# A change to a kernel

A Trainium2 kernel in raw Bass. Each change is traced through the code before it is run; then its result is given, and at the end why.

## The inputs

From the reference program:

~~~python
D_MODEL = 1024
BATCH = 1
SEQ = 512
DEPTH = 2
N_META = 16
MLA_HEADS = 8
Q_LORA = 384
KV_LORA = 256
QK_NOPE = 64
QK_ROPE = 32
V_HEAD = 64
ROPE_THETA = 10000.0
Q_BLOCK = 128
HG_HEADS = 4
HG_KDIM = 128
HG_VDIM = 128
HG_CHUNK = 64
D_FF = 2816
EPS = 1e-6
NEG_BIG = -1e30
F_MIN = 1e-20
MLA_WIDTH = MLA_HEADS * V_HEAD
HG_FWIDTH = HG_HEADS * HG_KDIM
HG_WIDTH = HG_HEADS * HG_VDIM
IN_SPLITS = (Q_LORA, KV_LORA, QK_ROPE, HG_FWIDTH, HG_FWIDTH, HG_WIDTH, HG_WIDTH, D_MODEL, D_MODEL)
D_IN = sum(IN_SPLITS)
DEPTH_2 = 1
SSM_WIDTH = D_MODEL // 2
SSM_GROUP = 16
SSM_GROUPS = SSM_WIDTH // SSM_GROUP
SSM_STATE = 64
N_HEADS = 8
HEAD_DIM = 64
ATTN_WIDTH = N_HEADS * HEAD_DIM
KV_DIM = HEAD_DIM
IDX_HEADS = 4
IDX_DIM = 64
INDEX_TOPK = 256
N_BRANCH = 2
D_FF_2 = -(-8 * D_MODEL // (3 * 256)) * 256
RMS_EPS = 1e-6
DT_MIN = 1e-3
DT_MAX = 1e-1
IN_SIZES = (SSM_WIDTH, ATTN_WIDTH, KV_DIM, KV_DIM, IDX_HEADS * IDX_DIM, IDX_DIM, IDX_HEADS, N_BRANCH * D_MODEL)
def setup_inputs(seed=0):
    out = dict(first_inputs(seed))
    for name, value in second_inputs(seed + 1).items():
        if name != "x":
            out[name + "_2"] = value
    return out
def setup_inputs(seed=0):
    import zlib
    import numpy as np
    out = dict(_drawn_inputs(seed))
    spreads = {}
    factors = {'ffn1_norm': 3.308,
     'mix_norm': 3.058,
     'q_norm': 8.0,
     'kv_norm': 8.0,
     'hg_lb_raw': 2.827,
     'hg_norm': 4.759,
     'ffn2_norm': 3.972,
     'norm1_g_2': 4.723,
     'A_re_2': 64.0,
     'A_im_2': 36.392,
     'log_dt_2': 36.976,
     'B_re_2': 51.296,
     'B_im_2': 51.168,
     'C_re_2': 51.352,
     'C_im_2': 51.816,
     'b_glu_2': 44.317,
     'q_norm_g_2': 8.0,
     'k_norm_g_2': 8.0,
     'idx_k_norm_g_2': 7.672,
     'norm2_g_2': 3.569}
    for name, (base, spread) in spreads.items():
        noise = np.random.default_rng([zlib.crc32(name.encode()), seed]).standard_normal(out[name].shape)
        drawn = base * np.exp(spread * noise) if base else spread * noise
        out[name] = __import__('jax').numpy.asarray(drawn.astype(out[name].dtype))
    for name, factor in factors.items():
        out[name] = (out[name] * factor).astype(out[name].dtype)
    return out
~~~

## The kernel

This version passes the check below. Parts that the changes do not touch are left out, as marked.

~~~python
from contextlib import ExitStack
import itertools
import numpy as np
import concourse.bass as bass
from concourse import mybir
F32 = mybir.dt.float32
F32R = mybir.dt.float32r
I32 = mybir.dt.int32
ALU = mybir.AluOpType
ACT = mybir.ActivationFunctionType
AX = mybir.AxisListType.X
P = 128
# ... lines 13 to 23 left out
HG = 4
# ... lines 25 to 31 left out
NEG = -1e30
TAKEN = -3e38
# ... lines 34 to 78 left out
C_PH = C_KIDX + CH + 1
# ... lines 80 to 100 left out
def build(nc, a, out):
    with ExitStack() as ctx:
        place = [16512]
        def at(name, shape, dt=F32, offset=None):
# ... lines 105 to 133 left out
        nmx = at("nmx", [P, 48])
        rsum = at("rsum", [P, 2, 8])
# ... lines 136 to 170 left out
        S = {n: ctx.enter_context(nc.semaphore(n)) for n in ("apart warm s5v_in gate_sig gates_in split_hi split_done gemm_done evacuated norm_act x_ready ss_done rms_done rstd_ok "
# ... lines 172 to 177 left out
                  "sq_act sq_ok n2_sq n2_ss n2_rms n2_inv n2_done f_var vm_done vm_copied pool_step coef_ok rel_done is_done rel_used negm_ok rq_ok stored").split()}
# ... lines 179 to 247 left out
        negq = [negr[:, 64 * i * (i + 1):64 * (i + 1) * (i + 2)] for i in range(4)]
# ... lines 249 to 284 left out
            def ends(self, n, slot):
                return self.done[n][slot]
        class PlanHG(Plan):
            def __init__(self, steps, pattern, whole, silu, sig, f):
                self.silu, self.sig, self.f = silu, sig, f
                super().__init__(steps, lambda n: (KD, sum(pattern(n))) if n in whole else pattern(n), [(U_HG + q, KD) for q in range(16)])
        PLANS = (PlanHG(40, lambda n: ((0, 3), (0, 3), (0, 2))[n % 3] if n < 39 else (0, 0), (0, 24, 33), 23, 32, 34),
                 PlanHG(32, lambda n: (0, 4) if n < 26 else (0, 0), (0, 16, 24), 15, 23, 25))
        GATE_AT = (0, 1, 5, 7, 9, 11, 13, 15, 17, 19, 21, 23, 25, 29, 31, 33)
        OUT_AT = (3,) + GATE_AT[2:] + (35,)
        def real(l):
            return (N_META, SEQ) if l == DEPTH - 1 else (0, T1)
        IN2 = (10, 11, 12, 9, 8, 0, 1, 2, 3, 4, 5, 6, 7)
        KI, VW, K2, U0, Q0 = 2, 3, 4, 5, 9
        EARLY = 2
        LATE = EARLY + 7
        MORE2 = [(U_GATE2 + g, KD) for g in range(LATE, 16)] + [(U_GLU + j, 4) for j in range(4)] + [(U_PROJ2 + m, 4) for m in range(KD - 2)]
        GELU_AT, GLU_AT, HT_AT = 9, 13, 20
        def slices2(n):
            if n == 0:
                return 8, 3
            if n < 8:
                return 2, 2
            if n < 10:
                return 2, 1
            if n == 10:
                return 6, 3
            if n == 11:
                return 2, 1
            if n < 17:
                return 2, 1
            if n < 20:
                return 1, 0
            return (1, 1) if n < 30 else (1 if n == 30 else 0, 0)
        pbuf = [tmp[:, i * T1:(i + 1) * T1] for i in range(2)]
        ptbuf = [tmp[:, 2 * T1 + i * 640:2 * T1 + (i + 1) * 640].rearrange("p (c t) -> p c t", c=5) for i in range(2)]
        osb = tmp[:, 2336:2848]
        class Attn:
            def __init__(self, tt, name, sets, first=0):
                self.tt, self.first, self.groups = tt, first, len(tt) - first
                self.n = self.groups * HEADS
                self.sets = sets
                self.sem = {}
                self.meta = tt[0][1] < 128
                for s in "s_done max_done p_done pt_done pt_copied pv_done osb_ok mt_done mt_copied pm_done".split():
                    self.sem[s] = ctx.enter_context(nc.semaphore(f"{name}_{s}"))
                self.chunks = []
                for step in range(self.n):
                    i = first + step // HEADS
                    self.chunks.append([c for c in range(i + 1) if tt[c][1] == 128 or i == 0])
            def at(self, n):
                return self.first + n // HEADS, n % HEADS
            def score(self, n):
                return self.sets[n % 2]
            def turned(self, n, x, rows, sz):
                return bank[2][0:rows, x * 128:x * 128 + sz]
            def last(self, n):
                i, h = self.at(n)
                return self.meta and i > 0 and h == HEADS - 1
            def shared(self, n):
                return self.score(n)[:, 1, 384:512]
        vmeta, pmeta, tmeta = rstd2, ybuf[:, 0:256], ybuf[:, 256:512]
        at1 = [Attn(TT1, f"mla{l}", (aux45, pair[1]), int(l == DEPTH - 1)) for l in range(DEPTH)]
        PLAN2 = Plan(32, slices2, MORE2)
        at2 = Attn(TT2, "dsa", (aux45[:, 0:1, :], aux45[:, 1:2, :]))
        def rounds_until(A, n):
            return n + 1 + sum(1 for i in range(A.groups) if HEADS * i + HEADS + 1 < n)
        def mask1(i, c0, c1):
            return 0, 0, None
        def mask2(i, c0, c1):
            return 0, c1 - c0, negq[i]
        block = ctx.enter_context(nc.Block())
        @block.sync
        def _(sp):
            def load(l, k, src, kt, i=0):
                sp.wait_ge(S["gemm_done"], U(l, k, i) + 1)
                apart(sp)
                sp.dma_start(raw[:, k % SPL, 0:kt * P].rearrange("p (k m) -> p k m", k=kt), src).then_inc(raw_loaded[k % SPL], 16)
            def cols(w, l, k0, kt, c0):
                if l is None:
                    v = w[k0 * P:(k0 + kt) * P, :].rearrange("(k p) m -> p k m", p=P)
                    return v[:, :, bass.ds(c0, P)]
                v = w[:, k0 * P:(k0 + kt) * P, :].rearrange("l (k p) m -> l p k m", p=P)
                return v[bass.ds(l, 1), :, :, bass.ds(c0, P)].rearrange("l p k m -> (l p) k m")
            def ffn(l, ub, gate, up, down, up0):
                f0, k = 0, ub
                for nf in SEGS:
                    with sp.Fori(0, nf // 2) as i:
                        for j in range(2):
                            f, kj = f0 + j, k + 2 * j
                            load(l, kj, cols(gate, l, 0, KD, f * P + i * (2 * P)), KD, i)
                            load(l, kj + 1, cols(up, l, 0, KD, up0 + f * P + i * (2 * P)), KD, i)
                    k += 2 * nf
                    with sp.Fori(0, KD // 4) as i:
                        for j in range(4):
                            load(l, k + j, cols(down, l, f0, nf, j * P + i * (4 * P)), nf, i)
                    k += KD
                    f0 += nf
            def ffn_w(l, ub, gate, up, down, up0, hold=False):
                for j in range(PLAIN):
                    load(l, ub + 2 * j, cols(gate, l, 0, KD, j * P), KD)
                    if hold and j == 0:
                        sp.wait_ge(h_in[3], 16)
                    load(l, ub + 2 * j + 1, cols(up, l, 0, KD, up0 + j * P), KD)
                for g in range(1, 4):
                    k = ub + W_FIRST + 16 * (g - 1)
                    with sp.Fori(0, 4) as i:
                        load(l, k, cols(up, l, 0, KD, up0 + BLOCK * g * P + i * P), KD, i)
                        load(l, k + 1, cols(gate, l, 0, KD, BLOCK * g * P + i * P), KD, i)
                        for j in range(2):
                            load(l, k + 2 + j, cols(down, l, BLOCK * (g - 1), BLOCK, j * P + i * (2 * P)), BLOCK, i)
                for t, k, ms in singles():
                    load(l, ub + k, cols(up, l, 0, KD, up0 + (PLAIN + t) * P), KD)
                    load(l, ub + k + 1, cols(gate, l, 0, KD, (PLAIN + t) * P), KD)
                    for j, m in enumerate(ms):
                        load(l, ub + k + 2 + j, cols(down, l, 3 * BLOCK, BLOCK, m * P), BLOCK)
                k = ub + W_END
                with sp.Fori(0, KD // 4) as i:
                    for j in range(4):
                        load(l, k + j, cols(down, l, 4 * BLOCK, W_TAIL, j * P + i * (4 * P)), W_TAIL, i)
            def tiles(l, ub, w, n, kt, c0=0):
                with sp.Fori(0, n // 4) as i:
                    for j in range(4):
                        load(l, ub + j, cols(w, l, 0, kt, c0 + j * P + i * (4 * P)), kt, i)
            for l in range(DEPTH):
                ffn_w(l, U_F1, a["ffn1_w_gu"], a["ffn1_w_gu"], a["ffn1_w_down"], DFF, l == 0)
                for j in range(KQ + KKV):
                    load(l, U_C + j, cols(a["w_in"], l, 0, KD, j * P), KD)
                load(l, U_C + 5, cols(a["w_kpe"], l, 0, KD, 0), KD)
                for j in range(6):
                    load(l, U_UQ + j, cols(a["w_uq"], l, 0, KQ, j * P), KQ)
                for j in range(8):
                    load(l, U_UKV + j, cols(a["w_ukv"], l, 0, KKV, (j // 2 + j % 2 * 4) * P), KKV)
                h0 = QLORA + KVLORA + ROPE
                for n, sec in enumerate((0, 3, 1, 2)):
                    for j in range(4):
                        load(l, U_HG + 4 * n + j, cols(a["w_in"], l, 0, KD, h0 + sec * 512 + j * P), KD)
                tiles(l, U_GATE, a["w_in"], 2 * KD, KD, h0 + 2048)
                tiles(l, U_PROJ, a["w_proj_attn"], KD, 4)
                tiles(l, U_PROJ + KD, a["w_proj_rec"], KD, 4)
                tiles(l, U_WO, a["w_out"], KD, KD)
# ... lines 426 to 435 left out
        def _(pool):
# ... lines 437 to 497 left out
            def tables(b):
                if b == 0:
                    pool.wait_ge(S["coef_ok"], 1)
                for tab, na, nb, xr, xi, kn in ((WW[b % 2], 0, 1, Dr, Di, CH), (EE[b % 2], 2, 3, Cr, Ci, CH + 1)):
                    if b >= 2:
                        pool.wait_ge(S["mk_done" if kn == CH else "y_done"], b - 1)
                    for g0, n in ((0, 8),) if kn == CH else ((0, 4), (4, 4)):
# ... lines 505 to 513 left out
                        add = nc.gpsimd.tensor_tensor(part, part, t, ALU.add)
                        if g0 + n == 8:
                            add.then_inc(S["tab_ok"], 1)
                            tabs[0] += 1
                            pool.wait_ge(S["tab_ok"], tabs[0])
                        else:
                            pstep(add)
# ... lines 521 to 550 left out
        def _(pe):
# ... lines 552 to 662 left out
            def ffn_w(l, ub, fi, x0, T, nrm, fs):
                th = T // 2
                for j in range(2 * PLAIN):
                    gemm(l, ub + j, KD, (xh, xl), th,
                         ready=(lambda kk: (S["x_ready"], x0 + kk + 1)) if j == 0 else None,
                         sums=((norm_sum, (nrm, T)),) if j == 0 else None)
                n0 = W_PAIRS * fs
                def block(g):
                    o = tiles_of(g)
                    return (ah[:, o:o + BLOCK, :], al[:, o:o + BLOCK, :]), fi * FT + BLOCK * (g + 1)
                for g in range(1, 4):
                    with pe.Fori(0, 4) as i:
                        turn(l, ub + W_FIRST + 16 * (g - 1), n0 + 4 * (g - 1) + i, i, fs, th, *block(g - 1))
                for t, k, ms in singles():
                    turn(l, ub + k, n0 + t, 0, fs, th, *block(3), len(ms), own_pair(t, ub))
                k = ub + W_END
                for part in (range(W_TAIL - 1), (W_TAIL - 1,)):
                    for j in range(2):
                        for kk in part:
                            if j == 0:
                                pe.wait_ge(S["a_ready"], fi * FT + 4 * BLOCK + kk + 1)
                            gemm(l, k + j, W_TAIL, (ah, al), th, part=(kk,))
                for j in range(2, KD):
                    gemm(l, k + j, W_TAIL, (ah, al), th)
            def ffn(l, ub, fi, x0, T, nrm):
                th = T // 2
                k, f0 = ub, 0
                for g, nf in enumerate(SEGS):
                    peel = 0
                    if g == 0:
                        peel = 1
                        for j in range(4 * peel):
                            gemm(l, k + j, KD, (xh, xl), th,
                                 ready=(lambda kk: (S["x_ready"], x0 + kk + 1)) if j == 0 else None,
                                 sums=((norm_sum, (nrm, T)),) if j == 0 else None)
                    with pe.Fori(0, nf // 2 - peel) as i:
                        for j in range(4):
                            gemm(l, k + 4 * peel + j, KD, (xh, xl), th, i)
                    k += 2 * nf
                    with pe.Fori(0, KD // 4) as i:
                        for j in range(4):
                            gemm(l, k + j, nf, (ah, al), th, i,
                                 ready=(lambda kk, f0=f0: (S["a_ready"], fi * FT + f0 + kk + 1)) if j == 0 else None)
                    k += KD
                    f0 += nf
            def proj(l, ub, y, th, yr, t0=0):
                with pe.Fori(0, KD // 4) as i:
                    for j in range(4):
                        gemm(l, ub + j, 4, y, th, i, ready=(lambda kk: (S["yo_ready"], yr + kk + 1)) if j == 0 else None, t0=t0)
            def wo(l, ub, th, m0):
                for part in (range(KD - 1), (KD - 1,)):
                    for j in range(2):
                        for kk in part:
                            if j == 0:
                                pe.wait_ge(S["m_ready"], m0 + kk + 1)
                            gemm(l, ub + j, KD, (mh, ml), th, part=(kk,))
                for j in range(2, KD):
                    gemm(l, ub + j, KD, (mh, ml), th)
            def attention(A, lhs_q, rhs_k, v_of, mask_of, between=None, after=None, tail=None):
                tt, sm = A.tt, A.sem
                ctr = {"r": 0}
                def scores(n):
                    i, h = A.at(n)
                    st, sz = tt[i]
                    K = st + sz
                    wide = K > 512
                    if n >= 2:
                        pe.wait_ge(sm["p_done"], n - 1)
                        if A.last(n - 2):
                            pe.wait_ge(sm["mt_copied"], A.at(n - 2)[0])
                    if h == 0 and A is at2:
                        pe.wait_ge(S["negm_ok"], i + 1)
                    to = A.score(n)
                    parts = [(to[:, 0, :], 0, K)] if not wide else [(to[:, 0, :], 0, K // 2), (to[:, 1, :], K // 2, K)]
                    for b, c0, c1 in parts:
                        mm = nc.tensor.matmul(b[0:sz, 0:c1 - c0], lhs_q(h, st, sz), rhs_k(h, c0, c1), start=True, stop=mask_of(i, c0, c1)[2] is None)
                        m0, m1, msk = mask_of(i, c0, c1)
                        if msk is not None:
                            mm = nc.tensor.matmul(b[0:sz, m0:m1], identr[:, :] if sz == P else ident[0:sz, 0:sz], msk, start=False, stop=True)
                    mm.then_inc(sm["s_done"], 1)
                def round_free():
                    r = ctr["r"]
                    if r:
                        pe.wait_ge(sm["pt_copied"], r)
                        apart(pe)
                    ctr["r"] += 1
                def turn(n):
                    i, h = A.at(n)
                    st, sz = tt[i]
                    pe.wait_ge(sm["p_done"], n + 1)
                    apart(pe)
                    round_free()
                    for x, c in enumerate(A.chunks[n]):
                        ks, kn = tt[c]
                        mm = nc.tensor.transpose(A.turned(n, x, kn, sz), pbuf[n % 2][0:sz, ks:ks + kn], ident[0:sz, 0:sz])
                    mm.then_inc(sm["pt_done"], 1)
                    if A.last(n):
                        nc.tensor.transpose(A.shared(n), pmeta[0:sz, 128 * (i % 2):128 * (i % 2) + 128], ident).then_inc(sm["mt_done"], 1)
                def shared_values(n):
                    i = A.at(n)[0]
                    pe.wait_ge(sm["mt_copied"], i)
                    nc.tensor.matmul(bank[3], tmeta[:, 128 * (i % 2):128 * (i % 2) + 128], vmeta[:, :],
                                     start=False, stop=True).then_inc(sm["pm_done"], 1)
                def values(n):
                    i, h = A.at(n)
                    st, sz = tt[i]
                    if h == 0 and n:
                        pe.wait_ge(sm["osb_ok"], n // HEADS)
                    pe.wait_ge(sm["pt_copied"], rounds_until(A, n))
                    if n < HEADS:
                        apart(pe)
                    own = sorted(A.chunks[n])
                    for x in own:
                        ks, kn = tt[x]
                        mm = nc.tensor.matmul(bank[3][0:sz, h * 64:h * 64 + 64], ptbuf[n % 2][0:kn, x, 0:sz], v_of(x, kn, h),
                                              start=x == own[0] and (h == 0 or i == 0 or not A.meta), stop=x == i and (i == 0 or not A.meta))
                    mm.then_inc(sm["pv_done"], 1)
                    if A.last(n):
                        shared_values(n)
                def turn_out(i):
                    st, sz = tt[i]
                    pe.wait_ge(sm["osb_ok"], i - A.first + 1)
                    round_free()
                    for j in range(4):
                        mm = nc.tensor.transpose(bank[2][:, j * 128:j * 128 + sz], osb[0:sz, j * 128:(j + 1) * 128], ident[0:sz, 0:sz])
                    mm.then_inc(sm["pt_done"], 1)
                scores(0)
                for n in range(A.n):
                    if n + 1 < A.n:
                        scores(n + 1)
                    if between is not None:
                        between(n)
                    turn(n)
                    if after is not None:
                        after(n)
                    if n >= 1:
                        values(n - 1)
                    if n >= 2 and (n - 2) % HEADS == HEADS - 1:
                        turn_out(A.at(n - 2)[0])
                values(A.n - 1)
                if tail is not None:
                    tail(0)
# ... lines 805 to 807 left out
            def v_turns(src, base, tiles=range(len(TT1)), free=None):
                for i in tiles:
# ... lines 810 to 815 left out
                    for j in range(4):
                        mm = nc.tensor.transpose(bank[3 - i % 2][0:sz, j * 128:(j + 1) * 128], src(j, st, sz), ident)
                    mm.then_inc(S["vt_done"], 1)
            for l in range(DEPTH):
# ... lines 820 to 831 left out
                def rotate(u, pa=aux45, src=SG):
                    pe.wait_ge(S["evacuated"], U(l, u) + 1 + PAIRS)
                    for h in range(2):
                        mm = nc.tensor.matmul(pa[:, h, 0:th], rotm, tm(src)[:, h * th:(h + 1) * th], start=True, stop=True)
# ... lines 836 to 875 left out
                attention(at1[l], lambda h, st, sz: qT[:, h, st:st + sz], lambda h, c0, c1: kT[:, h, c0:c1],
# ... lines 877 to 1064 left out
            attention(at2, lambda h, st, sz: q2[64 * (h % 2):64 * (h % 2) + 64, h // 2, st:st + sz],
                      lambda h, c0, c1: kk2[64 * (h % 2):64 * (h % 2) + 64, c0:c1],
# ... lines 1067 to 1072 left out
        def _(act):
# ... lines 1074 to 1077 left out
            nc.scalar.activation(nmx[:, 0:1], nmx[:, 0:1], ACT.Square)
# ... lines 1079 to 1088 left out
            def prep(src, gain, hi, T, sq=SQ):
                nc.scalar.activation(tm(sq, T), src, ACT.Square)
                nc.scalar.activation(hi, src, ACT.Copy, scale=gain).then_inc(S["norm_act"], 1)
            def rms(n, T, width, dst, pa=aux45, e=0, f=1.0):
                act.wait_ge(S["ss_done"], n + 1)
                nc.scalar.activation(halves(dst[:, 0:T], T), pa[:, :, 0:T // 2], ACT.Sqrt, scale=1.0 / (width * f * f),
# ... lines 1095 to 1104 left out
            def w_tile(fs, kk, T, own):
                if kk >= 2:
                    act.wait_ge(S["w_t"], 4 * fs + kk - 1)
                nc.scalar.activation(tm((SQ, SQA)[kk % 2], T), hT[:, kk, T1 - T:T1], ACT.Copy, scale=own(kk)).then_inc(S["w_x"], 1)
# ... lines 1109 to 1194 left out
            def residual_twice(l, ub, nrm, gain, T):
                for m in range(KD):
                    act.wait_ge(S["evacuated"], U(l, ub + m) + 1 + PAIRS)
                    hm = hT[:, m, T1 - T:T1]
                    nc.scalar.activation(xh[:, m, 0:T], hm, ACT.Copy, scale=gain(m)).then_inc(S["norm_act"], 1)
# ... lines 1200 to 1202 left out
                    nc.scalar.activation(tm((SG, US)[m % 2], T), hm, ACT.Square, scale=vec[:, V_GAIN + 48 + m:V_GAIN + 49 + m]).then_inc(S["sq_act"], 1)
                    ahead(l, ub + m)
                act.wait_ge(S["ss_done"], nrm + 1)
                nc.scalar.activation(halves(rstd2[:, :], T), aux45[:, :, 0:T // 2], ACT.Copy, scale=EPS).then_inc(S["f_var"], 1)
# ... lines 1207 to 1212 left out
            def gate(l, ub, g, T, sets):
                act.wait_ge(S["evacuated"], U(l, ub + g) + 1 + PAIRS)
                if l is None:
                    ins = nc.scalar.activation(gst[:, g % 2, 0:T], gst[:, g % 2, 0:T], ACT.Tanh, scale=0.5)
# ... lines 1217 to 1232 left out
            def attention(A, between=None, scale=None):
                tt, sm = A.tt, A.sem
                for n in range(A.n):
                    i, h = A.at(n)
                    st, sz = tt[i]
                    K = st + sz
# ... lines 1239 to 1241 left out
                    if A.meta and i > 0:
                        if h == 0 and i - A.first >= 2:
                            act.wait_ge(sm["mt_done"], i - 2)
                        nc.scalar.activation(pmeta[0:sz, 128 * (i % 2) + 16 * h:128 * (i % 2) + 16 * h + 16], A.score(n)[0:sz, 0, 0:16], ACT.Exp,
                                             bias=nmx[0:sz, n:n + 1])
                    if K > 512:
                        src, dst = A.score(n)[0:sz, :, 0:K // 2], pbuf[n % 2][0:sz, 0:K].rearrange("p (a t) -> p a t", a=2)
                    else:
                        src, dst = A.score(n)[0:sz, 0, 0:K], pbuf[n % 2][0:sz, 0:K]
                    nc.scalar.activation(dst, src, ACT.Exp, bias=nmx[0:sz, n:n + 1], scale=1.0 if scale is None else scale[0:sz, n:n + 1],
                                         accum_out=rsum[0:sz, i % 2, h:h + 1]).then_inc(sm["p_done"], 1)
# ... lines 1253 to 1270 left out
            for l in range(DEPTH):
# ... lines 1272 to 1291 left out
                nc.scalar.activation(rsum[:, 1, 7:8], eps[:, 0:1], ACT.Exp)
                def hg_inputs(n):
# ... lines 1294 to 1301 left out
                    if n == PLANS[l].sig:
                        act.wait_ge(S["evacuated"], U(l, U_HG + 12) + PAIRS)
                        for j in range(4):
                            nc.scalar.activation(HK[:, j, :], HF[:, j, :], ACT.Sigmoid, scale=-1.0)
# ... lines 1306 to 1312 left out
                for i, (st, sz) in enumerate(TT1):
# ... lines 1314 to 1330 left out
                    nc.scalar.activation(HQ[:, :, st:st + sz], bank[2].rearrange("p (h t) -> p h t", h=HG)[:, :, 0:sz],
                                         ACT.Copy, scale=128 ** -0.5).then_inc(S["o_evac"], 1)
# ... lines 1333 to 1337 left out
                nc.scalar.activation(halves(tm(HRMS), T1), aux45[:, :, 0:T1 // 2], ACT.Sqrt,
                                     scale=1.0 / 128, bias=eps[:, 0:1]).then_inc(S["hgrms"], 1)
# ... lines 1340 to 1351 left out
            def s5_tables(g, m):
# ... lines 1353 to 1360 left out
                if (g, m) == (1, 4):
                    act.wait_ge(S["s5_pre"], 2)
                    nc.scalar.activation(PT.rearrange("p n g k -> p (n g k)"), ANG, ACT.Sin, scale=TWO_PI_IN).then_inc(S["act_step"], 1)
# ... lines 1364 to 1370 left out
            nc.scalar.activation(rstd2[:, :], rstd2[:, :], ACT.Sqrt, scale=1.0 / D, bias=eps[:, 3:4]).then_inc(S["rms_done"], 1)
# ... lines 1372 to 1374 left out
            def square2(j):
                src = (ki2, kk2, q2[:, 0, :], q2[:, 1, :], q2[:, 2, :], q2[:, 3, :])[j]
                if j >= 1:
                    act.wait_ge(S["n2_ss"], j)
                nc.scalar.activation(tm(SQ, SEQ), src, ACT.Square).then_inc(S["n2_sq"], 1)
            def rms2(j):
# ... lines 1381 to 1383 left out
                nc.scalar.activation(tm(GS, SEQ), bank[2], ACT.Sqrt, scale=1.0 / 64, bias=eps[:, 0:1]).then_inc(S["n2_rms"], 1)
# ... lines 1385 to 1391 left out
            def relu(n):
                K = 128 * (n // 4 + 2)
# ... lines 1394 to 1396 left out
                nc.scalar.activation(relb[n % 2][:, 0:K], bank[n % 2][:, 0:K], ACT.Relu, scale=1.0 / 16).then_inc(S["rel_done"], 1)
# ... lines 1398 to 1414 left out
            def angles(b):
                act.wait_ge(S["s5_pre"], 3 + b)
                nc.scalar.activation(tmp[:, 0:512], tmp[:, 0:512], ACT.Sin, scale=-TWO_PI_IN, bias=con[:, C_PH + 5:C_PH + 6])
                nc.scalar.activation(tmp[:, 512:1024], tmp[:, 512:1024], ACT.Sin,
                                     scale=con[:, C_PH + 4:C_PH + 5]).then_inc(S["act_step"], 1)
# ... lines 1420 to 1469 left out
            def s5_out(n):
                if n == 27:
                    act.wait_ge(at2.sem["pt_copied"], 29)
# ... lines 1473 to 1496 left out
                if 0 <= j < 4:
                    act.wait_ge(S["evacuated"], U(None, U_GLU + j) + 1 + PAIRS)
                    nc.scalar.activation(glu[j], glu[j], ACT.Tanh, scale=0.5, bias=hbg[:, j:j + 1]).then_inc(S["gl_sig"], 1)
                    ahead(None, U_GLU + j)
                j = n - GLU_AT - 2
                if 0 <= j < 4:
                    act.wait_ge(S["gl_in"], 4 + j + 1)
                    nc.scalar.activation(ah[:, 4 + j, 0:SEQ], glu[j], ACT.Copy, scale=0.5).then_inc(S["gl_hi"], 1)
            act.wait_ge(S["rq_ok"], 1)
            attention(at2, s5_out, rq)
            assert [MORE2[q][0] - U_PROJ2 for n in range(30) for x in range(2) for q in PLAN2.ends(n, x)][-1] == 4
            ahead(None, U_PROJ2 + 5)
            act.wait_ge(at2.sem["pt_copied"], at2.n + at2.groups)
# ... lines 1510 to 1517 left out
        def _(dve):
            step = Seq(dve, S["dve_step"])
            v = nc.vector
            def evac(l, k, dst, scale, th, i=0, alone=False, units=1):
                dve.wait_ge(S["gemm_done"], U(l, k, i) + 1 + SPL)
                v.tensor_tensor(halves(dst, th), psum_pair(0 if alone else k, th), halves(scale, th), ALU.mult).then_inc(S["evacuated"], units)
            def evac_tanh(k, dst, gate):
                dve.wait_ge(S["gemm_done"], U(None, k) + 1 + SPL)
                v.scalar_tensor_tensor(dst, gate, 1.0, psum_pair(k, SEQ // 2).rearrange("p a t -> p (a t)"), ALU.add, ALU.mult).then_inc(S["evacuated"], 1)
            def prep(t, src, gain, hi, lo, T, first, sq=SQ):
# ... lines 1528 to 1530 left out
                else:
                    v.tensor_tensor(tm(SQA, T), tm(SQA, T), tm(sq, T), ALU.add)
                return v.scalar_tensor_tensor(lo, src, gain, hi.bitcast(F32), ALU.mult, ALU.subtract).then_inc(S["x_ready"], 1)
# ... lines 1534 to 1537 left out
            def add_residual(l, k, m, factor, T, i=0, units=1):
                dve.wait_ge(S["gemm_done"], U(l, k, i) + 1 + SPL)
                hm = hT[:, m, T1 - T:T1] if isinstance(m, int) else hT[:, bass.ds(m, 1), T1 - T:T1].rearrange("p o t -> p (o t)")
                v.scalar_tensor_tensor(halves(hm, T // 2), psum_pair(k, T // 2), factor, halves(hm, T // 2),
                                       ALU.mult, ALU.add).then_inc(S["evacuated"], units)
# ... lines 1543 to 1547 left out
            def residual_twice(l, ub, factor, t0, gain, T):
                def tile(m):
# ... lines 1550 to 1556 left out
                    for dst, sq in ((SQA, SQ2[m % 2]), (A32, (SG, US)[m % 2])):
                        if m == 0:
                            ins = v.tensor_copy(tm(dst, T), tm(sq, T))
                        else:
                            ins = v.tensor_tensor(tm(dst, T), tm(dst, T), tm(sq, T), ALU.add)
# ... lines 1562 to 1567 left out
            def w_sums(l, k, n, i):
# ... lines 1569 to 1573 left out
                v.tensor_tensor(s1_, a21, a22, ALU.add).then_inc(S["w_own"], 1)
# ... lines 1575 to 1605 left out
            def turn(l, k, n, i, T, factor, f, tile, ms, following):
# ... lines 1607 to 1615 left out
                v.tensor_tensor(u2_c11, aux[:, 1:3, 0:th], twice(p1), ALU.add).then_inc(S["w_read"], 1)
# ... lines 1617 to 1622 left out
                v.tensor_tensor(halves(tm(SQ, T), th), aux[:, 1:3, 0:th], twice(u2), ALU.add).then_inc(S["w_read"], 1)
                dve.wait_ge(S["gemm_done"], U(l, k + 1, i) + 1 + SPL)
                dve.wait_ge(S["w_read"], n * 2 + 2)
                v.tensor_tensor(halves(tm(GS, T), th), aux[:, 0:2, 0:th], twice(u3), ALU.add).then_inc(S["w_up"], 1)
# ... lines 1627 to 1629 left out
                v.tensor_tensor(tm(US)[:, th:T], aux[:, 3, 0:th], u4, ALU.add).then_inc(S["w_free"], 1)
# ... lines 1631 to 1660 left out
                    if j == 2:
                        w_tlo(fs, 2, th)
                        w_tlo(fs, 3, th)
                        w_sums(l, ub + W_FIRST, n0, 0)
                for g in range(1, 4):
                    with dve.Fori(0, 4) as i:
                        k = ub + W_FIRST + 16 * (g - 1)
                        turn(l, k, n0 + 4 * (g - 1) + i, i, T, factor, fi * FT + BLOCK * g + i, tiles_of(g) + i, (i * 2, i * 2 + 1), k + 4)
                for t, k, ms in singles():
                    turn(l, ub + k, n0 + t, 0, T, factor, fi * FT + PLAIN + t, (PLAIN + t) % (2 * BLOCK), ms,
                         ub + k + 2 + len(ms) if t + 1 < W_PAIRS else None)
                last(ub + W_END)
            def ffn(l, ub, fi, T, factor, last, hook):
                k, f0, th = ub, 0, T // 2
                apart(dve)
                for g, nf in enumerate(SEGS):
                    with dve.Fori(0, nf // 2) as i:
                        for j in range(2):
                            kj, tile = k + 2 * j, j + i * 2
                            evac(l, kj, tm(GS, T), rstd[:, 0:T], th, i)
                            evac(l, kj + 1, tm(US, T), rstd[:, 0:T], th, i)
                            dve.wait_ge(S["evacuated"], U(l, kj + 1, i) + 1 + PAIRS)
                            a_mult(fi * FT + f0 + tile, T)
                            a_lo(fi * FT + f0 + tile, tile, T)
                    k += 2 * nf
                    if g < len(SEGS) - 1:
                        for m in range(KD):
                            add_residual(l, k + m, m, factor, T)
                            hook(g, m)
                    else:
                        last(k)
                    k += KD
                    f0 += nf
            def gate(l, ub, g, T, sets, scale):
                if g >= 2:
                    dve.wait_ge(gate_stored[g % 2], sets * (KD * 16) + g // 2 * 16)
                evac(l, ub + g, gst[:, g % 2, 0:T], scale, T // 2)
            def gated(l, k, m, gates, T):
                if l is None:
                    return evac_tanh(k, gates[:, m, :], gates[:, m, :])
                evac(l, k, gates[:, m, :], gates[:, m, :], T // 2)
            def merged(l, ub, gates, T, m0):
                def lo(m):
                    dve.wait_ge(S["mhi_done"], m0 + m + 1)
                    v.tensor_tensor(ml[:, m, 0:T], tm(MB[m % 2], T), mh[:, m, 0:T].bitcast(F32), ALU.subtract).then_inc(S["m_ready"], 1)
                for m in range(KD):
                    if m >= 2:
                        dve.wait_ge(S["m_ready"], m0 + m - 1)
                    buf = tm(MB[m % 2], T)
                    if l is None:
                        evac_tanh(ub + m, buf, gates[:, KD + m, :])
                    else:
                        evac(l, ub + m, buf, gates[:, KD + m, :], T // 2)
                    dve.wait_ge(S["evacuated"], U(l, ub + m) + 1 + PAIRS)
                    v.tensor_tensor(buf, buf, gates[:, m, :], ALU.add).then_inc(S["m_done"], 1)
                    if m >= 1:
                        lo(m - 1)
                lo(KD - 1)
            def attention(A, out_to, between=None, before=None, scale=None, tail=None):
                tt, sm = A.tt, A.sem
                ctr = {"r": 0}
                def row_max(n):
                    i, h = A.at(n)
                    st, sz = tt[i]
                    K = st + sz
                    dve.wait_ge(sm["s_done"], n + 1)
                    if A is not at2:
                        c0 = K // 2 if K > 512 else 0
# ... lines 1729 to 1734 stand in the diff
                        top = v.tensor_tensor(nmx[0:sz, n:n + 1], nmx[0:sz, n:n + 1], scale[0:sz, n:n + 1], ALU.mult)
                    top.then_inc(sm["max_done"], 1)
                def copies(n):
                    i, h = A.at(n)
                    st, sz = tt[i]
                    chunks = A.chunks[n]
                    ctr["r"] += 1
                    dve.wait_ge(sm["pt_done"], ctr["r"])
                    if n >= 2:
                        dve.wait_ge(sm["pv_done"], n - 1)
                    kn = tt[chunks[0]][1]
                    v.tensor_copy(ptbuf[n % 2][0:kn, chunks[0]:chunks[-1] + 1, 0:sz],
                                  bank[2].rearrange("p (c t) -> p c t", c=4)[0:kn, 0:len(chunks), 0:sz]).then_inc(sm["pt_copied"], 1)
                    if A.last(n):
                        dve.wait_ge(sm["mt_done"], i)
                        v.tensor_copy(tmeta[:, 128 * (i % 2):128 * (i % 2) + 128], A.shared(n)).then_inc(sm["mt_copied"], 1)
                def normalise(i):
                    st, sz = tt[i]
                    dve.wait_ge(sm["pv_done"], (i - A.first + 1) * HEADS)
                    if A.meta and i > 0:
                        dve.wait_ge(sm["pm_done"], i)
                    step(v.reciprocal(rinv[0:sz, i % 2, :], rsum[0:sz, i % 2, :]))
                    v.tensor_tensor(osb[0:sz, :].rearrange("p (h d) -> p h d", h=HEADS),
                                    bank[3][0:sz, :].rearrange("p (h d) -> p h d", h=HEADS),
                                    rinv[0:sz, i % 2, :].unsqueeze(2).broadcast_to([sz, HEADS, 64]), ALU.mult).then_inc(sm["osb_ok"], 1)
                def copy_out(i):
                    st, sz = tt[i]
                    ctr["r"] += 1
                    dve.wait_ge(sm["pt_done"], ctr["r"])
                    v.tensor_copy(out_to[:, :, st:st + sz], bank[2].rearrange("p (j t) -> p j t", j=4)[:, :, 0:sz]).then_inc(sm["pt_copied"], 1)
                    dve.wait_ge(sm["pt_copied"], ctr["r"])
                row_max(0)
                for n in range(A.n):
                    if n + 1 < A.n:
                        row_max(n + 1)
                    if before is not None:
                        before(n)
                    copies(n)
                    if between is not None:
                        between(n)
                    if n >= 1 and (n - 1) % HEADS == HEADS - 1:
                        normalise(A.at(n - 1)[0])
                    if n >= 2 and (n - 2) % HEADS == HEADS - 1:
                        copy_out(A.at(n - 2)[0])
                normalise(len(tt) - 1)
                if tail is not None:
                    tail(0)
                copy_out(len(tt) - 1)
            v.memset(nmx[:, 0:1], 1.0).then_inc(S["warm"], 1)
            dve.wait_ge(S["params_in"], 16)
            for m in range(KD):
                if m >= 1:
                    dve.wait_ge(S["x_ready"], m)
                prep(m, hT[:, m, :], vec[:, V_GAIN + m:V_GAIN + m + 1], xh[:, m, :], xl[:, m, :], T1, m == 0, SQ2[m % 2])
            r0, r1 = (vec[:, V_LAYER + 10 * l + 5:V_LAYER + 10 * l + 9] for l in range(2))
            step(v.tensor_tensor(lbt[:, 0, :], r0, r1, ALU.max))
            v.tensor_tensor(lbt[:, 1, :], r0, lbt[:, 0, :], ALU.subtract)
            v.tensor_tensor(lbt[:, 2, :], r1, lbt[:, 0, :], ALU.subtract).then_inc(S["cur_ok"], 1)
            dve.wait_ge(S["act_step"], 1)
            step(v.tensor_tensor(lbt[:, 3, :], lbt[:, 1, :], lbt[:, 2, :], ALU.add))
            step(v.reciprocal(lbt[:, 4, :], lbt[:, 3, :]))
            step(v.tensor_tensor(lbt[:, 1, :], lbt[:, 1, :], lbt[:, 4, :], ALU.mult))
            step(v.tensor_tensor(lbt[:, 2, :], lbt[:, 2, :], lbt[:, 4, :], ALU.mult))
            step(v.tensor_tensor(lbt[:, 2, :], lbt[:, 1, :], lbt[:, 2, :], ALU.add))
            v.tensor_tensor(lpar[:, 0, 5:9], lbt[:, 1, :], lbt[:, 1, :], ALU.subtract)
            step(v.tensor_tensor(lpar[:, 1, 5:9], lbt[:, 2, :], lbt[:, 1, :], ALU.subtract))
            for l in range(DEPTH):
                v.tensor_scalar(lpar[:, l, 9:13], lpar[:, l, 5:9], -1.0, 1.0, ALU.mult, ALU.add)
                v.tensor_copy(lpar[:, l, 0:5], vec[:, V_LAYER + 10 * l:V_LAYER + 10 * l + 5])
                step(v.tensor_copy(lpar[:, l, 13:14], vec[:, V_LAYER + 10 * l + 9:V_LAYER + 10 * l + 10]))
            dve.wait_ge(S["consts_in"], 16)
            v.tensor_copy(identr[:, :], ident)
# ... lines 1807 to 1809 left out
            for l in range(DEPTH):
# ... lines 1811 to 1824 left out
                def rope(n, pa=aux45, src=SG):
                    dve.wait_ge(S["rot_done"], 3 * l + n + 1)
                    v.tensor_tensor(tm(US), tm(src), con[:, C_COS:C_COS + T1], ALU.mult)
# ... lines 1828 to 1830 left out
                    v.tensor_tensor(tm(ROPED[n]), tm(US), tm(A32), ALU.add).then_inc(S["rope_ready"], 1)
# ... lines 1832 to 1874 left out
                def hg_inputs(n):
                    hg_evac(n, 1)
                    if PLANS[l].f <= n < PLANS[l].f + 4:
                        j = n - PLANS[l].f
                        dve.wait_ge(S["hg_act"], l * 12 + 8 + j + 1)
                        step(v.tensor_scalar(HF[:, j, :], HF[:, j, :], pcur[:, 9 + j:10 + j], pcur[:, 5 + j:6 + j], ALU.mult, ALU.add))
# ... lines 1881 to 1895 left out
                for i, (st, sz) in enumerate(TT1):
# ... lines 1897 to 1899 left out
                    def merge(m, n, sz=sz):
# ... lines 1901 to 1906 left out
                        src = bank[n % 2][0:sz, :].rearrange("p (h t) -> p h t", h=HG)
                        if m == 0:
                            v.copy_predicated(dst, msk.broadcast_to([sz, HG, sz]), src[:, :, 0:sz]).then_inc(S["merged_lv"], 1)
                        else:
                            hm = 1 << (m - 1)
                            nb_ = sz // (2 * hm)
                            v.copy_predicated(dst.rearrange("p h (b m) -> p h b m", m=2 * hm)[:, :, :, hm:],
                                              msk.rearrange("p o (b m) -> p o b m", m=2 * hm)[:, :, :, hm:].broadcast_to([sz, HG, nb_, hm]),
                                              src[:, :, 0:sz // 2].rearrange("p h (b m) -> p h b m", m=hm)).then_inc(S["merged_lv"], 1)
# ... lines 1916 to 1954 left out
                    else:
                        for h in range(HG):
                            ins = v.scalar_tensor_tensor(Sst[:, h, :], Sst[:, h, :], HF[:, h, st + sz - 1:st + sz], ds[:, h, :], ALU.mult, ALU.add)
# ... lines 1958 to 1989 left out
            def reduce_angle(x, t):
                step(v.tensor_scalar(t, x, 1.0 / (2 * np.pi), MAGIC, ALU.mult, ALU.add))
                step(v.tensor_scalar(t, t, MAGIC, None, ALU.subtract))
                for part in (TWO_PI_HI, TWO_PI_MID, TWO_PI_LO):
                    step(v.scalar_tensor_tensor(x, t, -part, x, ALU.mult, ALU.add))
                return v.tensor_scalar(x, x, PI_IN, -PI_IN, ALU.min, ALU.max)
            def turns(y, t):
                step(v.tensor_scalar(t, y, MAGIC, MAGIC, ALU.add, ALU.subtract))
# ... lines 1998 to 2003 left out
            def discretise():
# ... lines 2005 to 2018 left out
                step(v.tensor_scalar(cth, thr, float(np.pi / 2), None, ALU.add))
# ... lines 2020 to 2023 left out
                for n in (1, 2, 3, 0):
                    step(v.tensor_scalar(ang4[:, n], ang4[:, 0], con[:, C_PH + n:C_PH + n + 1], None, ALU.add))
# ... lines 2026 to 2037 left out
                step(v.tensor_tensor(den, c0_, c1_, ALU.add))
                step(v.reciprocal(den, den))
                for dst, (x1, y1), (x2, y2), op in ((cr, (nr, ar), (abi, ai), ALU.add), (ci, (abi, ar), (nr, ai), ALU.subtract)):
# ... lines 2041 to 2047 left out
                for n, (dst, x1, x2, op) in enumerate(((Dr, Br, Bi, ALU.subtract), (Di, Bi, Br, ALU.add))):
# ... lines 2049 to 2069 left out
            v.tensor_tensor(halves(rstd2[:, :], th), aux67[:, :, 0:th], halves(rstd2[:, :], th), ALU.add).then_inc(S["f_var"], 1)
# ... lines 2071 to 2085 left out
            def index_score(n):
                i, h = n // 4 + 1, n % 4
                K = 128 * (i + 1)
                dve.wait_ge(S["rel_done"], n + 1)
                w = vtk[:, i, 64 + h:65 + h]
                if h == 0:
                    v.tensor_scalar(negm[i], relb[n % 2][:, 0:K], w, None, ALU.mult).then_inc(S["rel_used"], 1)
                else:
                    v.scalar_tensor_tensor(negm[i], relb[n % 2][:, 0:K], w, negm[i], ALU.mult, ALU.add).then_inc(S["rel_used"], 1)
                dve.wait_ge(S["rel_used"], n + 1)
                if h == 3:
                    step(v.tensor_tensor(negm[i][:, K - 128:K], negm[i][:, K - 128:K], causal, ALU.add))
            def select():
                for i in range(1, 4):
                    for r in range(TOPK // 8):
                        step(v.max(top8[:, :], negm[i]))
                        step(v.match_replace(negm[i], top8[:, :], negm[i], TAKEN))
                        yield
                    v.tensor_scalar(negq[i], negm[i], TAKEN * 0.5, NEG, ALU.is_gt, ALU.mult).then_inc(S["negm_ok"], 1)
# ... lines 2105 to 2123 left out
            for j in range(13):
# ... lines 2125 to 2131 left out
                if j == VW + 2:
# ... lines 2133 to 2135 left out
                    v.tensor_copy(negq[0], causal).then_inc(S["negm_ok"], 1)
# ... lines 2137 to 2150 left out
            for b in range(4):
# ... lines 2152 to 2155 left out
                step(v.tensor_tensor(x1t, x1t, x2t, ALU.add))
                v.tensor_tensor_scan(z_out, m8, x1t, 0.0, ALU.mult, ALU.add).then_inc(S["z_ok"], 1)
# ... lines 2158 to 2185 left out
            def s5_out(n):
# ... lines 2187 to 2192 left out
                if 0 <= j < 4:
                    dve.wait_ge(S["y_in"], 64)
                    uv = uT[:, j, :].rearrange("p (c j) -> p j c", j=CH)
                    v.scalar_tensor_tensor(uv, uv, vec[:, V_D + j:V_D + j + 1], yT[:, j, :].rearrange("p (j c) -> p j c", j=CH),
                                               ALU.mult, ALU.add).then_inc(S["gl_in"], 1)
# ... lines 2198 to 2202 left out
                if 0 <= j < 4:
                    dve.wait_ge(S["gl_sig"], j + 1)
                    v.scalar_tensor_tensor(glu[j], glu[j], 1.0, uT[:, j, :], ALU.add, ALU.mult).then_inc(S["gl_in"], 1)
# ... lines 2206 to 2216 left out
            attention(at2, oT, s5_out, lambda n: more2(n, 0), rq, proj_evac)
# ... lines 2218 to 2227 left out
def shape_constants():
# ... lines 2229 to 2231 left out
    c[:, C_CAUSAL:C_CAUSAL + P] = np.where(r[None, :] <= r[:, None], 0.0, NEG)
# ... lines 2233 to 2300 left out
~~~

## The check

Each version is built for the chip and then run in the instruction-level simulator with its race detector on. The run must end, and the outputs must be finite and agree with the reference within bounds. A version can fail by a data race, a semaphore race, a deadlock, NaN or inf, wrong values, a read of memory that it has not written, or a refusal by the build. The simulator fills memory that was never written with NaN and refuses most reads of bytes that still belong to an earlier tile.

## Change 1, to the kernel above

~~~diff
--- before.py
+++ after.py
@@ -1729,6 +1729,8 @@
                         own = A.score(n)[0:sz, int(K > 512), st - c0:K - c0]
                         step(v.tensor_tensor(own, own, causal[0:sz, 0:sz], ALU.add))
                     src = A.score(n)[0:sz, :, 0:K // 2] if K > 512 else A.score(n)[0:sz, 0, 0:K]
+                    if A is at2:
+                        step(v.tensor_tensor_reduce(src, src, negq[i].bitcast(F32)[0:sz, 0:K], 1.0, NEG, ALU.add, ALU.max, rsum[0:sz, 1, 0:1]))
                     top = v.tensor_reduce(nmx[0:sz, n:n + 1], src, mybir.AxisListType.XY if K > 512 else AX, ALU.max, negate=True)
                     if scale is not None:
                         step(top)
~~~

### Trace

1. The single hunk is in the DVE `row_max(n)`. For `A is at2` it adds a `tensor_tensor_reduce`:
   - In place on `src`, the score bank in PSUM.
   - Second input `negq[i].bitcast(F32)[0:sz, 0:K]` in SBUF; ops add, then max.
   - Reduced value into `rsum[0:sz, 1, 0:1]`; wrapped in `step`, on `dve_step`.
   The `tensor_reduce` into `nmx` stays.

2. Shapes. `negq[i] = negr[:, 64*i*(i+1):64*(i+1)*(i+2)]` is 128 columns for i=0, 256 for i=1 and 512 for i=3. With 128-row tiles, which `index_score` implies by `K = 128 * (i + 1)`, K has these same values. `src` is then `A.score(n)[0:sz, 0, 0:K]`, since K never exceeds 512. The widths agree.

3. Is an operand illegal? One tensor input is in PSUM and one in SBUF. The Trainium skill allows VectorE one PSUM tensor input and lets it write 4-byte PSUM words; both hold. The builder's signature for this call is not visible, so a refusal cannot be excluded, but no printed line points to one.

4. Who writes `negq[i]` before this read? DVE does, by `v.tensor_copy(negq[0], causal).then_inc(S["negm_ok"], 1)` and by the last line of each `select` tile. PE waits `S["negm_ok"], i + 1` at h==0 before scores, and `row_max` waits `s_done, n + 1`. The read is ordered through PE.

5. Is the mask now added twice? `mask2` still returns `negq[i]`, so PE has already accumulated it. A masked score becomes about -2e30, finite in fp32, and its Exp is still zero. An unmasked score gains 0. The second addition alone leaves the softmax intact.

6. Can ACT or PE meet the new PSUM write? `scores(n)` waits `p_done, n - 1`, so Exp(n-2) has left that bank. DVE starts after `s_done`, and `step` puts a wait before the reduce. Further, `top.then_inc(sm["max_done"], 1)` comes after both. at2 alternates `aux45[:, 0:1, :]` and `aux45[:, 1:2, :]`, so adjacent heads use different banks. The line `top.then_inc` closes this.

7. Who else owns `rsum[:, 1, 0]`? ACT's Exp has `accum_out=rsum[0:sz, i % 2, h:h + 1]`. For i=0, n=0..7, ACT writes slot 0, so no overlap arises within these heads. For i=1, n=8, h=0, ACT writes exactly `rsum[:, 1, 0]`. The same happens at i=3, n=24.

8. Is DVE's write at n=9 ordered after Exp(8)? DVE runs `row_max(8)` in trip 7 and raises `max_done` to 9, which lets ACT go to Exp(8). DVE then runs `copies(7)`, which needs turn(7) on PE and thus `p_done` 8, namely Exp(7). In trip 8 it runs `row_max(9)`, waiting `s_done` 10. PE's `scores(9)` waits `p_done, n - 1` = 8, again only Exp(7). The first printed wait that needs Exp(8) is turn(8), `p_done` 9, whose transpose is consumed by `copies(8)`, after `row_max(9)`. So Exp(8)'s accumulator write and DVE's new write at n=9 reach the same four bytes per partition with nothing printed between them.

9. Could another hook order them? `before(8)` is called after `row_max(9)`. `between(7)` is `s5_out(7)`, before `row_max(9)`; parts of it and of ACT's wait lines are left out. Its printed waits, `y_in` and `gl_sig`, are not on Exp(8). The printed lines give no order.

10. Later heads: `row_max(10)` follows `scores(10)`, which waits `p_done` 9, so it comes after Exp(8) and overwrites the finished sum. In trip 16 `row_max(17)` precedes `normalise(1)`. Thus `step(v.reciprocal(rinv[0:sz, i % 2, :], rsum[0:sz, i % 2, :]))` inverts a score maximum for head 0 instead of its exponential sum. Head 0 of tiles 1 and 3 would be wrong on every schedule.

11. Tile 0 is unaffected in `rinv` because it reads slot 0. The earlier MLA use of slot 1 was finished by the time `normalise(len(tt) - 1)` ran on this same engine, behind `pv_done`, so no earlier ACT sum remains pending there.

12. Two faults follow from the borrowed scratch cell. The unordered ACT and DVE writes at n=8/9 are met first, while the attention runs and the detector is on; the wrong denominator for head 0 shows only in the final comparison. The doubled mask is harmless. The forecast is a data race on `rsum[:, 1, 0]`, with wrong values behind it.

Verdict before the run: it fails with a data race (chance of passing: 3 in 100).

### Result

The version failed with a data race.

~~~text
RaceCondition: Single-core race (core 0)
WRITE(rsum_72) without proper synchronization with prior op WRITE(rsum_72) which is Activation instruction #1532, but this WRITE is only synchronized with Activation instructions through #1528.
Prior Instruction I-24562 : ACT Activation wait:S[dsa_pt_done]>=7 out=[dt.float32@tmp_63_set:[[3168, 128], [1, 256]], dt.float32@rsum_72_set+8:[[16, 128], [1, 1]]] in=[dt.float32@aux_set:[[2048, 128], [1, 256]], dt.float32@nmx_71_set+8:[[48, 128], [1, 1]], dt.float32@s5v_67_set+8:[[96, 128], [1, 1]], 0] func=ActivationFunctionType.Exp  update:S[dsa_p_done]++1
Current Instruction I-30323 : DVE TENSOR_TENSOR_REDUCE_ADD_MAX wait:S[dsa_s_done]>=10 out=[dt.float32@aux_set+512:[[2048, 128], [1, 256]], dt.float32@rsum_72_set+8:[[16, 128], [1, 1]]] in=[dt.float32@aux_set+512:[[2048, 128], [1, 256]], dt.float32@negr_83_set+128:[[1280, 128], [1, 256]], -1000000000000000000000000000000, 1] isa_opcode=174 verify=True op_name=TENSOR_TENSOR_REDUCE_ADD_MAX rd1_en=True subdim=0 shape=CustomDveShape.TTSS imm2=0.0 row=1 perf_max=0 stateful=False 
~~~

## Trying a fix

Step 8 found this race. DVE's row_max(9), behind dsa_s_done>=10, writes rsum_72_set+8, which is rsum[:, 1, 0]; ACT #1532 is Exp(8), reading nmx_71_set+8, and DVE is ordered only after ACT #1528. A repair can put the scratch result outside rsum.

~~~diff
--- before.py
+++ after.py
@@ -1731,5 +1731,5 @@
                     src = A.score(n)[0:sz, :, 0:K // 2] if K > 512 else A.score(n)[0:sz, 0, 0:K]
                     if A is at2:
-                        step(v.tensor_tensor_reduce(src, src, negq[i].bitcast(F32)[0:sz, 0:K], 1.0, NEG, ALU.add, ALU.max, rsum[0:sz, 1, 0:1]))
+                        step(v.tensor_tensor_reduce(src, src, negq[i].bitcast(F32)[0:sz, 0:K], 1.0, NEG, ALU.add, ALU.max, nmx[0:sz, n:n + 1]))
                     top = v.tensor_reduce(nmx[0:sz, n:n + 1], src, mybir.AxisListType.XY if K > 512 else AX, ALU.max, negate=True)
                     if scale is not None:
~~~

The fused maximum goes to nmx column n, which this engine overwrites after the step wait and before max_done lets Exp(n) read it. The column's older readers precede the existing reduce under the same waits. rsum then belongs to the Exp sums again, so step 10's wrong denominators go too. The doubled mask is finite. What remains is a left-out reuse of the mask's bytes after s_done, or an unseen limit of the builder; both seem unlikely. Chance of passing: 88 in 100.

The patched version passed the check.

The run confirms that the race is gone and that the outputs stay within bounds with the mask added twice; the patched version was not run on a chip. The patch cures the fault and adds no order. The fused add and maximum stay, though `top` now overwrites the maximum before anything reads it. That `max_done` holds back Exp(n), and that `step` waits, rested on left-out lines. No other printed place needs mending.

## Why change 1 failed

The rule is the message's: two engines' writes to the same bytes need an ordering. Before the change, DVE touched `rsum` in the printed attention lines only to read it in `normalise(i)`, behind `pv_done` for the whole tile, so the Exp sums were complete by then.

A chip would be harmed (not run): the Trainium skill's architecture page calls unsynchronised concurrent access a real hazard. Whichever write won, later `row_max` calls would replace the sum before `normalise(1)` inverts it.

The trace in hindsight. The forecast was right, and step 8 decided it. Step 9 rested on left-out parts of the hooks, and the message settles that they gave no order. Step 3's doubt about a refusal is settled too, since the build went through to a run. Step 6 relied on `step`, whose class is left out, and on ACT's wait for `max_done`, which is left out too; the pass of the patched version is consistent with both. Step 10's second fault, head 0 of tiles 1 and 3 divided by a score maximum, follows from the code but was never seen alone; the patched version does not have it, because its reduction no longer writes `rsum`. Step 5's harmless doubled mask was not tested by the failure, but the patched version keeps it and passes.

To carry over. When an added instruction borrows part of a live buffer for its result, list every instruction that reads or writes those bytes, including through `accum_out`. Check that a wait, or a chain of waits, orders the accesses of different engines where one of them writes, also where the software pipeline runs one step ahead. Then check that the new write does not replace a value that is still to be read.
